# A change to a kernel

A Trainium2 kernel in raw Bass. Each change is traced through the code before it is run; then its result is given, and at the end why.

## The inputs

From the reference program:

~~~python
D_MODEL = 1024
BATCH = 1
SEQ = 512
DEPTH = 2
CHUNK = 64
Q_BLOCK = 128
HEAD_DIM = 64
HEADS_FOX = 6
HEADS_SB = 5
HEADS_DSA = 5
IDX_HEADS = 8
IDX_DIM = 64
DSA_TOPK_MAX = 256
D_FF = 4 * D_MODEL
PLE_DIM = 256
ROPE_THETA = 10000.0
LN_EPS = 1e-5
N_BRANCH = 3
NEG = -1e30
DEEPNORM_ALPHA = (2 * DEPTH) ** 0.25
DEEPNORM_BETA = (8 * DEPTH) ** -0.25
W_FOX = HEADS_FOX * HEAD_DIM
W_SB = HEADS_SB * HEAD_DIM
W_DSA = HEADS_DSA * HEAD_DIM
IN_SPLITS = (W_FOX, W_FOX, W_FOX, HEADS_FOX,
             W_SB, W_SB, W_SB,
             W_DSA, HEAD_DIM, HEAD_DIM,
             IDX_HEADS * IDX_DIM, IDX_DIM, IDX_HEADS,
             N_BRANCH * D_MODEL)
C_IN = sum(IN_SPLITS)
D_NSA = 512
D_LRU = 512
D_CONV = 512
D_MIX = D_NSA + D_LRU + D_CONV
N_HEADS = D_NSA // HEAD_DIM
N_KV = 2
N_REP = N_HEADS // N_KV
KV_W = N_KV * HEAD_DIM
L_CMP = 32
S_CMP = 16
CMP_HIDDEN = 256
L_SLC = 64
K_SEL = 16
WINDOW = 512
LRU_BLOCKS = 8
LRU_BLOCK_W = D_LRU // LRU_BLOCKS
LRU_CONV = 4
def setup_inputs(seed=0):
    out = dict(first_inputs(seed))
    for name, value in second_inputs(seed + 1).items():
        if name != "x":
            out[name + "_2"] = value
    return out
def setup_inputs(seed=0):
    import zlib
    import numpy as np
    out = dict(_drawn_inputs(seed))
    spreads = {}
    factors = {'b_forget': 2.748,
     'norm_g_2': 3.154,
     'b_gate_2': 22.011,
     'cmp_pos_2': 8.0,
     'lru_b_a_2': 25.983,
     'lru_b_i_2': 8.0,
     'conv_dw_b_2': 5.063,
     'conv_ln_g_2': 8.0,
     'conv_ln_b_2': 8.0,
     'final_g_2': 8.051,
     'lru_conv_b_2': 2.795}
    for name, (base, spread) in spreads.items():
        noise = np.random.default_rng([zlib.crc32(name.encode()), seed]).standard_normal(out[name].shape)
        drawn = base * np.exp(spread * noise) if base else spread * noise
        out[name] = __import__('jax').numpy.asarray(drawn.astype(out[name].dtype))
    for name, factor in factors.items():
        out[name] = (out[name] * factor).astype(out[name].dtype)
    return out
~~~

## The kernel

This version passes the check below. Parts that the changes do not touch are left out, as marked.

~~~python
from contextlib import ExitStack
import math
import numpy as np
import concourse.bass as bass
from concourse import mybir
F32 = mybir.dt.float32
F32R = mybir.dt.float32r
BF16 = mybir.dt.bfloat16
I32 = mybir.dt.int32
ALU = mybir.AluOpType
ACT = mybir.ActivationFunctionType
AX = mybir.AxisListType.X
# ... lines 13 to 16 left out
QB = SEQ // P
# ... lines 18 to 74 left out
def plan(nc, ctx):
    S = Plan()
    S.nc = nc
# ... lines 78 to 82 left out
    S.raw = [at(f"w_raw{s}", [P, W], F32, 4 * s) for s in range(SLOTS)]
    S.wh = [at(f"w_hi{s}", [P, W], F32R, 16 + 4 * s) for s in range(SLOTS)]
    S.wl = [at(f"w_lo{s}", [P, W], F32R, 32 + 4 * s) for s in range(SLOTS)]
    S.xh = at("x_hi", [P, KT * SEQ], F32R, 48)
    S.xl = at("x_lo", [P, KT * SEQ], F32R, 64)
    S.gates = at("gates", [P, 3 * KT * SEQ], F32, 80)
    S.ml = at("merged_lo", [P, KT * SEQ], F32R, 80)
    S.plep = at("ple_proj", [P, KT * SEQ], F32, 80)
    S.qkv = at("proj", [P, A_NPROJ * SEQ], F32, 96)
    S.t = at("ln_in", [P, KT * SEQ], F32, 96)
    S.yacc = at("ffn_sum", [P, KT * SEQ], F32, 96)
    S.praw = at("p_raw", [P, 2 * SEQ], F32, 112)
    S.ph = at("p_hi", [P, 2 * SEQ], F32R, 116)
    S.pl = at("p_lo", [P, 2 * SEQ], F32R, 120)
    S.r = [at(f"idx_relu{e}", [P, SEQ], F32, 96 + 2 * e) for e in range(2)]
    S.sacc = at("idx_sum", [P, 9 * P], F32, 100)
    S.nz = [at(f"neg_abs{e}", [P, n], F32, kb) for e, n, kb in ((0, 3 * P, WK + 16.5), (1, SEQ, 128))]
    S.score = at("idx_score", [P, 9 * P], F32, 140)
    S.dmask = at("sparse_mask", [P, 9 * P], BF16, 144.5)
    S.rh = at("rhs_hi", [P, KT * SEQ], F32R, 130)
    S.rl = at("rhs_lo", [P, KT * SEQ], F32R, 146)
    S.vt = at("v_tok", [P, QB * A_NVT * P], F32, 148)
    S.otok = at("o_tok", [P, QB * D], F32, 162)
    S.mh = at("merged_hi", [P, KT * SEQ], F32R, 162)
    S.cos = at("cos", [P, SEQ], F32, 178)
    S.sin = at("sin", [P, SEQ], F32, 180)
    S.con = at("constants", [P, C_N], F32, 182)
    S.ones = at("ones", [P, P], F32, 185.75)
    S.negones = at("neg_ones", [P, P], F32, 186.25)
    S.idb = at("ident_bf", [P, P], BF16, 186.75)
    S.causb = at("causal_bf", [P, P], BF16, 187)
    S.strictb = at("strict_bf", [P, P], BF16, 187.25)
    S.chunkb = at("chunk_bf", [P, P], BF16, 187.5)
    S.wk = [at(f"work{n}", [P, SEQ], F32, WK + 2 * n) for n in range(8)]
    S.sp = at("softplus_sum", [P, 11 * P], F32, WK + 6)
    S.stk_w = at("stick_weights", [P, 10 * P], F32, WK + 11.5)
    S.c = at("log_f_sum", [P, SEQ], F32, WK + 16)
# ... lines 120 to 123 left out
    S.prmA = small("params_a", DEPTH * PA_N)
    S.cur = small("params_cur", PA_N)
    S.nm = [small(f"neg_max{e}", 1) for e in range(4)]
    S.rs = [small(f"row_sum{e}", 1) for e in range(4)]
    S.rinv = [small(f"row_inv{e}", 1) for e in range(2)]
    S.top = [small(f"top8_{b}", 8) for b in range(3)]
    S.tick = small("tick", 32)
    S.eps = small("ln_eps", 1)
    S.spare = small("spare", 1)
    S.res = at("residual", [P, KT * SEQ], F32, 80)
    S.q = at("b_q", [P, 4 * SEQ], F32, 96)
    S.kv = {n: at(f"b_{n}", [P, SEQ], F32, 104 + 2 * i) for i, n in enumerate(("kc", "ks", "kw", "vc", "vs", "vw", "gl"))}
    S.vbd = at("cmp_values", [P, 2 * 4 * HD], F32, 110)
    S.vtok = {"s": at("b_vs_tok", [P, SEQ], F32, 174.75), "w": at("b_vw_tok", [P, SEQ], F32, 112)}
    S.gate = at("b_gate_tok", [P, QB * 3 * B_HEADS], F32, 116)
    S.cm = at("cmp_norm", [P, 2 * QB * B_HEADS], F32, 116.5)
    S.mnh, S.mnl = at("nsa_hi", [P, 4 * SEQ], F32R, 142), at("nsa_lo", [P, 4 * SEQ], F32R, 118)
    S.zl, S.zc, S.zn = (at(f"silu_z_{n}", [P, 4 * SEQ], F32, 118 + 8 * i) for i, n in enumerate(("lru", "conv", "nsa")))
    S.uc = at("glu_out", [P, 4 * UC_W], F32, 142)
    S.cpt = at("cmp_turned", [P, 2 * SEQ], F32, 150.5)
    S.cacc = at("conv_sum", [P, 4 * SEQ], F32, 150.5)
    S.up = at("lru_in", [P, 4 * UP_W], F32, 158.5)
    S.la = at("lru_log_a", [P, 4 * SEQ], F32, 158.5)
    S.xc = at("lru_conv", [P, 4 * SEQ], F32, 166.75)
    S.xch, S.xcl = at("lru_conv_hi", [P, 4 * SEQ], F32R, 142), at("lru_conv_lo", [P, 4 * SEQ], F32R, 158.5)
    S.hkh, S.hkl = (at(f"cmp_hid_k_{n}", [P, 2 * NB2], F32R, 176.75 + d) for n, d in (("hi", 0), ("lo", 0.5)))
    S.kcb = at("cmp_keys", [P, HD], F32, 177.75)
    S.blk = [at(f"cmp_blocks_{n}", [P, 16 * NB2], F32, WK + kb) for kb, n in ((4, "k"), (0, "v"))]
    S.blkl = [at(f"cmp_blocks_{n}_lo", [P, 16 * NB2], F32R, WK + kb) for kb, n in ((4, "k"), (0, "v"))]
    S.blkh = [at(f"cmp_blocks_{n}_hi", [P, 16 * NB2], F32R, kb) for kb, n in ((122, "k"), (118, "v"))]
    S.lri, S.lrt = at("lru_i", [P, 4 * SEQ], F32, 142), at("lru_tmp", [P, 4 * SEQ], F32, 166.75)
    S.lnsq = [S.kv["vc"], S.kv["vw"], S.kv["kc"], S.wk[1]]
    S.lnstd = S.kv["vw"]
    S.unh, S.unl = at("un_hi", [P, 4 * SEQ], F32R, WK + 8), at("un_lo", [P, 4 * SEQ], F32R, 150.5)
    S.hvh, S.hvl = at("cmp_hid_v_hi", [P, SEQ], F32R, WK + 2), at("cmp_hid_v_lo", [P, SEQ], F32R, 104)
    S.pos = at("positions", [P, SEQ], I32, 166.75)
    S.tab = [at(f"angle{n}", [P, SEQ], F32, 118 + 2 * n) for n in range(4)]
    S.prmB = at("params_b", [P, SEQ], F32, WK + 16)
    S.cmask = small("cmp_mask", QB * 32)
    S.curB = small("params_b_cur", PB_N)
    S.lam = [small(f"lam{n}", 4) for n in range(5)]
    S.rg = [small(f"gate_inv{e}", 1) for e in range(2)]
    S.eps2, S.halfpi, S.tiny = small("rms_eps", 1), small("half_pi", 1), small("tiny", 1)
    S.ps = [nc.alloc_psum_tensor(f"bank{n}", [P, SEQ], F32) for n in range(8)]
    S.X = S.ps[4:]
    S.cmx, S.csum = ([S.X[3][:, 256 + 32 * n + 16 * h:256 + 32 * n + 16 * h + 16] for h in range(2)] for n in range(2))
    def sem(name):
        return ctx.enter_context(nc.semaphore(name))
    def ring(name):
        return [sem(f"{name}{s}") for s in range(SLOTS)]
    S.raw_landed, S.hi_ready, S.lo_ready = ring("raw_landed"), ring("hi_ready"), ring("lo_ready")
    S.unit_done, S.bank_free = ring("unit_done"), ring("bank_free")
    S.sem = sem
    S.con_landed = sem("con_landed")
    S.x_ready = sem("x_ready")
    S.scaled = sem("scaled")
# ... lines 180 to 192 left out
    S.d_staged = sem("d_staged")
    S.stk_z = sem("stk_z")
    S.stk_na = sem("stk_na")
    S.stk_ln = sem("stk_ln")
    S.stk_sp = sem("stk_sp")
    S.stk_c = sem("stk_c")
    S.stk_a = sem("stk_a")
    S.stk_o = sem("stk_o")
    S.stk_oev = sem("stk_oev")
    S.ot_ready = sem("ot_ready")
    S.ot_hi = sem("ot_hi")
    S.ot_done = sem("ot_done")
    S.merge_x = sem("merge_x")
    S.merge_done = sem("merge_done")
    S.t_ready = sem("t_ready")
    S.ln_mean = sem("ln_mean")
    S.ln_off, S.ln_offsq, S.ln_v = sem("ln_off"), sem("ln_offsq"), sem("ln_v")
    S.ple_in, S.ple_out = sem("ple_in"), sem("ple_out")
    S.ln_d = sem("ln_d")
    S.norm_sq = sem("norm_sq")
    S.norm_var = sem("norm_var")
    S.norm_std = sem("norm_std")
    S.norm_y = sem("norm_y")
    S.norm_hi = sem("norm_hi")
    S.ffn_act = sem("ffn_act")
    S.ffn_h = sem("ffn_h")
    S.p_landed = sem("p_landed")
    S.p_ready = sem("p_ready")
    S.y_ready = sem("y_ready")
    S.out_done = sem("out_done")
    S.pb_landed = sem("pb_landed")
    S.ang_ready = sem("ang_ready")
    S.tab_ready = sem("tab_ready")
    S.res_ready = sem("res_ready")
    S.lam_in = sem("lam_in")
    S.lam_out = sem("lam_out")
    S.bvt_ready = sem("bvt_ready")
    S.bvt_done = sem("bvt_done")
    S.gl_done = sem("gl_done")
    S.gate_tanh = sem("gate_tanh")
    S.q0_zero = sem("q0_zero")
    S.b_rot_ready = sem("b_rot_ready")
    S.b_rope_done = sem("b_rope_done")
    S.xc_split = sem("xc_split")
    S.lru_ready = sem("lru_ready")
    S.lru_gate = sem("lru_gate")
    S.xc_free = sem("xc_free")
    S.a_ready = sem("a_ready")
    S.b2_ready = sem("b2_ready")
    S.beta_ready = sem("beta_ready")
    S.lru_scanned, S.lru_done = sem("lru_scanned"), sem("lru_done")
    S.blk_raw = [sem(f"blk_raw_{n}") for n in "kv"]
    S.blk_ready = sem("blk_ready")
    S.hid_act = sem("hid_act")
    S.hid_turned = sem("hid_turned")
    S.hid_split = sem("hid_split")
    S.kcb_ready = sem("kcb_ready")
    S.vbd_ready = sem("vbd_ready")
    S.cs_ready = sem("cs_ready")
    S.cexp_in = sem("cexp_in")
    S.cexp_out = sem("cexp_out")
    S.cp_ready = sem("cp_ready")
    S.cpt_ready = sem("cpt_ready")
    S.cpt_copied = sem("cpt_copied")
    S.dw_done, S.xc_hi = sem("dw_done"), sem("xc_hi")
    S.lc_done = sem("lc_done")
    S.cl_mean = sem("cl_mean")
    S.cl_d = sem("cl_d")
    S.cl_sq = sem("cl_sq")
    S.cl_var = sem("cl_var")
    S.cl_std = sem("cl_std")
    S.cl_y = sem("cl_y")
    S.cl_hi = sem("cl_hi")
    S.un_ready = sem("un_ready")
    S.first_out, S.first_added = sem("first_out"), sem("first_added")
    S.mc_y = sem("mc_y")
    S.mc_hi = sem("mc_hi")
    S.mc_ready = sem("mc_ready")
    S.mn_y = sem("mn_y")
    S.mn_hi = sem("mn_hi")
# ... lines 273 to 279 stand in the diff
class SoftmaxSems:
    def __init__(self, sem, stage):
        self.s = sem(f"{stage}_scores")
        self.max = sem(f"{stage}_max")
        self.p = sem(f"{stage}_probs")
        self.pt = sem(f"{stage}_turned")
        self.ptc = [sem(f"{stage}_turned_copied_{n}") for n in ("even", "odd")]
        self.o = sem(f"{stage}_out_ready")
        self.out = sem(f"{stage}_out_used")
class Step:
    def __init__(self, b, qk, v, norm, scale=None, ready=()):
        self.b = b
        self.ready = ready
        self.qk = qk
        self.v = v
        self.norm = norm
        self.scale = scale
def cols(t, j, n=SEQ, w=None):
    w = n if w is None else w
    return t[:, j * n:j * n + w] if isinstance(j, int) else t[:, bass.ds(j * n, w)]
def pe_unit(S, pe, u, g, out, rh, rl, ready=None, n0=0, bank=None):
    s = u % SLOTS
    pe.wait_ge(S.lo_ready[s], g + 1)
    pe.wait_ge(S.bank_free[s], g + 1 if bank is None else bank)
    for k in range(KT):
        if ready:
            pe.wait_ge(ready, n0 + k + 1)
        pe_tile(S, s, k, out, rh, rl, k, k == 0, k == KT - 1)
    return S.last
def pe_side_by_side(S, pe, us, g, rh, rl, ready, n0, banks=None, free=None):
    for k in range(KT):
        pe.wait_ge(ready, n0 + k + 1)
        for u in us:
            s = u % SLOTS
            if k == 0:
                pe.wait_ge(S.lo_ready[s], g + 1)
                pe.wait_ge(S.bank_free[s], banks[s] if banks else g + 1)
                if free:
                    free(s)
            pe_tile(S, s, k, S.ps[s][:, :], rh, rl, k, k == 0, k == KT - 1)
            if k == KT - 1:
                S.last.then_inc(S.unit_done[s], 1)
def pe_group(S, pe, u0, g, rh, rl, ready, n0, banks=None, wide=2, free=None):
    pe_side_by_side(S, pe, range(u0, u0 + wide), g, rh, rl, ready, n0, banks, free)
    for u in range(u0 + wide, u0 + SLOTS):
        if free:
            free(u % SLOTS)
        pe_unit(S, pe, u, g, S.ps[u % SLOTS][:, :], rh, rl,
                bank=banks[u % SLOTS] if banks else None).then_inc(S.unit_done[u % SLOTS], 1)
def pe_tile(S, s, w, out, rh, rl, k, first, last, lo=0, hi=P):
    nc = S.nc
    wh, wl = (t[s][lo:hi, w * P:(w + 1) * P] for t in (S.wh, S.wl))
    xh, xl = (t[lo:hi, k * SEQ:(k + 1) * SEQ] if isinstance(k, int) else t[lo:hi, bass.ds(k * SEQ, SEQ)] for t in (rh, rl))
    nc.tensor.matmul(out, wh, xh, start=first, stop=False)
    nc.tensor.matmul(out, wh, xl, start=False, stop=False)
    S.last = nc.tensor.matmul(out, wl, xh, start=False, stop=last)
def act_split(S, act, u, g):
    s = u % SLOTS
    act.wait_ge(S.raw_landed[s], 16 * (g + 2))
    S.nc.scalar.activation(S.wh[s][:, :], S.raw[s][:, :], ACT.Copy).then_inc(S.hi_ready[s], 1)
def sp_stream(S, sp, w_dram, groups):
    for s in range(SLOTS):
        sp.dma_start(S.raw[s][:, :], w_dram[s]).then_inc(S.raw_landed[s], 16)
    with sp.Fori(1, groups) as g:
        for s in range(SLOTS):
            sp.wait_ge(S.lo_ready[s], g)
            src = w_dram[bass.ds(g * SLOTS + s, 1), :, :].rearrange("a p n -> (a p) n")
            sp.dma_start(S.raw[s][:, :], src).then_inc(S.raw_landed[s], 16)
def pool_split(S, pool, s, g):
    pool.wait_ge(S.hi_ready[s], g + 1)
    S.nc.gpsimd.tensor_tensor(S.wl[s][:, :], S.raw[s][:, :], S.wh[s][:, :].bitcast(F32), ALU.subtract).then_inc(S.lo_ready[s], 1)
def pool_program(S, pool):
    nc = S.nc
    def splits(n, first):
        with pool.Fori(0, n) as g:
            for s in range(SLOTS):
                pool_split(S, pool, s, first + g)
    splits(DEPTH * A_GROUPS, 0)
    for L in range(DEPTH):
        first = B_BD // SLOTS
# ... lines 360 to 383 left out
def turned(S, n):
    return (S.X[2], S.ps[2])[n % 2]
def out_of(S, n):
    return (S.X[3], S.ps[3])[n % 2][:, 0:HD]
def attn_pe(S, pe, Z, n0, steps, ident, fill=None):
# ... lines 389 to 399 left out
    def turn(n):
        pe.wait_ge(Z.p, n0 + n + 1)
        if n >= 2:
            pe.wait_ge(Z.ptc[n % 2], n0 + n // 2 * 2)
        o = turned(S, n)
        for k in range(steps[n].b + 1):
            m = nc.tensor.transpose(o[:, k * P:(k + 1) * P], S.wk[4 + n % 2][:, k * P:(k + 1) * P], ident)
        m.then_inc(Z.pt, 1)
# ... lines 408 to 410 left out
    for n in range(N):
# ... lines 412 to 419 left out
        pe.wait_ge(Z.ptc[n % 2], n0 + n // 2 * 2 + 2)
# ... lines 421 to 426 left out
def attn_copy_turned(S, Z, eng, op, n0, n, steps):
    eng.wait_ge(Z.pt, n0 + n + 1)
# ... lines 429 to 431 left out
    op(S.wk[6 + n % 2][:, 0:w], turned(S, n)[:, 0:w]).then_inc(Z.ptc[n % 2], 2)
def attn_act(S, act, Z, n0, steps, after=None):
    nc = S.nc
    N = len(steps)
    def exps(n):
        act.wait_ge(Z.max, n0 + n + 1)
        if n >= 2:
            act.wait_ge(Z.pt, n0 + n - 1)
# ... lines 440 to 445 left out
    for n in range(N):
        if n % 2:
            attn_copy_turned(S, Z, act, lambda o, i: nc.scalar.activation(o, i, ACT.Copy), n0, n, steps)
# ... lines 449 to 452 left out
def attn_dve(S, dve, Z, n0, steps, after=None):
# ... lines 454 to 459 left out
    def store(n):
        nc.vector.reciprocal(S.rinv[n % 2][:, :], S.rs[n % 4][:, :])
        dve.drain()
        if steps[n].scale:
            steps[n].scale(n)
# ... lines 465 to 522 left out
def stk_bank(S, m):
    return (S.X[0], S.X[1], S.X[3], S.ps[2])[m % QB]
# ... lines 525 to 671 left out
def ln_act(S, act, n0, t, g, b, between=None):
    nc = S.nc
    for j in range(KT):
        act.wait_ge(S.norm_y, n0 * KT + j + 1)
        for o in (seq(S.xh, j), S.wk[4 + j % 4][:, :]):
            m = nc.scalar.activation(o, seq(t, j), ACT.Identity, scale=S.cur[:, g + j:g + j + 1], bias=S.cur[:, b + j:b + j + 1])
# ... lines 678 to 680 left out
def ln_last_act(S, act, n0, t, g, b):
    for j in range(KT):
# ... lines 683 to 685 left out
        scale, bias = S.cur[:, g + j:g + j + 1], S.cur[:, b + j:b + j + 1]
        S.nc.scalar.activation(S.wk[4 + j % 4][:, :], seq(t, j), ACT.Square, scale=scale, bias=bias).then_inc(S.norm_sq, 1)
        S.nc.scalar.activation(seq(S.res, j), seq(t, j), ACT.Identity, scale=scale, bias=bias)
# ... lines 689 to 723 left out
def gate_fill(S, pe, L, i, first, tiles):
    for x in tiles:
# ... lines 726 to 731 left out
        pe_tile(S, s, k, S.ps[u % 2][:, :], S.xh, S.xl, k, k == 0, k == KT - 1)
# ... lines 733 to 742 left out
def a_tensor(S, pe):
    nc = S.nc
    ident = S.con[:, C_ID:C_ID + P]
    for L in range(DEPTH):
# ... lines 747 to 750 left out
        for u in (24, 25):
            pe_unit(S, pe, u, G(u), S.ps[u % SLOTS][:, :], S.xh, S.xl).then_inc(S.unit_done[u % SLOTS], 1)
# ... lines 753 to 809 left out
        with pe.Fori(0, 2) as i:
            pe.wait_ge(S.ot_done, (L + 1) * KT)
            for jj in range(4):
# ... lines 813 to 818 left out
                for k in range(3):
                    pe_tile(S, s, k, S.ps[s][:, :], S.rh, S.rl, k, k == 0, k == 2)
# ... lines 821 to 827 left out
        ln_units_pe(S, pe, L * 2, S.t_ready, L * KT, S.t,
                    lambda x: pe_unit(S, pe, A_OUT + x, G(A_OUT + x), S.ps[(A_OUT + x) % SLOTS][:, :], S.mh, S.ml,
# ... lines 830 to 839 left out
        for u in (A_PLE, A_PLE + 1):
# ... lines 841 to 844 left out
            for o in range(4):
                if u > A_PLE:
                    ple_free(0, o)
                for k in range(2):
                    pe_tile(S, s, 2 * o + k, S.ps[o][:, :], S.ph, S.pl, k, k == 0, k == 1)
# ... lines 850 to 863 left out
        ln_units_pe(S, pe, L * 2 + 1, S.y_ready, L * KT + 2, S.yacc,
                    lambda x: pe_unit(S, pe, A_PG + x, G(A_PG + x), S.ps[(A_PG + x) % SLOTS][:, :], S.xh,
                                      S.xl).then_inc(S.unit_done[(A_PG + x) % SLOTS], 1))
def a_scalar(S, act, T):
    nc = S.nc
    def take(u, g, out, func, banks=SLOTS):
        s = u % SLOTS
        act.wait_ge(S.unit_done[s], g + 1)
        nc.scalar.activation(out, S.ps[u % banks][:, :], func).then_inc(S.bank_free[s], 1)
        act_split(S, act, u, g)
    for s in range(SLOTS):
        act.wait_ge(S.raw_landed[s], 16)
        nc.scalar.activation(S.wh[s][:, :], S.raw[s][:, :], ACT.Copy).then_inc(S.hi_ready[s], 1)
    for L in range(DEPTH):
        G = lambda u, i=0: L * A_GROUPS + u // SLOTS + i
        with act.Fori(0, 6) as i:
            for u in range(SLOTS):
                take(u, G(u, i), cols(S.qkv, i * SLOTS + u), ACT.Copy)
        for u in (24, 25):
            take(u, G(u), cols(S.qkv, u), ACT.Copy)
        vt = S.vt[:, :].rearrange("p (t c) -> p t c", t=QB)
        for v in range(A_NVT):
            act.wait_ge(S.vt_ready, L * A_NVT + v + 1)
            nc.scalar.activation(vt[:, :, v * P:(v + 1) * P], S.X[2 + v % 2][:, :].rearrange("p (t c) -> p t c", t=QB),
                                 ACT.Copy).then_inc(S.vt_done, 1)
# ... lines 889 to 894 left out
        def gate_take(j):
            u = A_GATE + j
            take(u, G(u), cols(S.gates, j), ACT.Copy, 2)
# ... lines 898 to 912 left out
        def fox_stage(e, i):
            src = S.qkv[64 * e:64 * e + 64, :]
            for t, u in ((e, A_FQ), (2 + e, A_FK)):
                nc.scalar.activation(S.wk[t][0:64, :], cols2(src, u * SEQ, i, SEQ, SEQ), ACT.Copy).then_inc(S.fox_staged, 1)
# ... lines 917 to 941 left out
        for i in range(2):
            act.wait_ge(S.stk_oev, L * 5 + i * 2 + 1)
            nc.scalar.activation(S.wk[2][:, :], cols(S.qkv, i + A_SK), ACT.Copy).then_inc(S.s_staged, 1)
            for e in range(2):
                r = slice(64 * e, 64 * e + 64)
                nc.scalar.activation(S.wk[e][r, :], cols2(S.qkv[r, :], A_SQ * SEQ, i, SEQ, SEQ), ACT.Copy).then_inc(S.s_staged, 1)
            stk_act(S, act, (L * 5 + i * 2) * QB, 2, lambda m: stk_gates(STK_FILL[i], 8, m))
        stk_act(S, act, (L * 5 + 4) * QB, 1, lambda m: stk_gates(STK_FILL[2], 4, m))
        for i in range(2):
            act.wait_ge(S.stk_oev, L * 5 + 6)
            for e in range(2):
                r = slice(64 * e, 64 * e + 64)
                nc.scalar.activation(S.wk[e][r, :], cols2(S.qkv[r, :], A_DQ * SEQ, i, SEQ, SEQ), ACT.Copy).then_inc(S.d_staged, 1)
# ... lines 955 to 958 left out
        for k in range(KT):
            act.wait_ge(S.ot_ready, L * KT + k + 1)
            nc.scalar.activation(S.rh[:, k * SEQ:(k + 1) * SEQ], S.X[k % 4][:, :], ACT.Copy).then_inc(S.ot_hi, 1)
        with act.Fori(0, 2) as i:
            for jj in range(4):
                for d in range(3):
                    t = cols(S.gates, i * SLOTS + d * KT + jj)
                    m = nc.scalar.activation(t, t, ACT.Tanh, scale=0.5)
# ... lines 967 to 986 left out
        def ple_take(d, o):
# ... lines 988 to 992 left out
            nc.scalar.activation(cols(S.plep, 4 * d + o), S.ps[o][:, :], ACT.Copy).then_inc(S.ple_out if o < 3 else S.bank_free[s], 1)
# ... lines 994 to 999 left out
        def ffn(q):
            with act.Fori(0, 2) as i:
                for j in range(SLOTS):
# ... lines 1003 to 1006 left out
                    nc.scalar.activation(S.wk[j % 2][:, :], S.ps[s][:, :], ACT.Relu).then_inc(S.bank_free[s], 1)
# ... lines 1008 to 1020 left out
        if L == DEPTH - 1:
            act.wait_ge(S.ang_ready, 1)
            nc.scalar.activation(S.sin[:, :], S.tab[2][:, :], ACT.Sin)
            nc.scalar.activation(S.cos[:, :], S.tab[3][:, :], ACT.Sin, scale=-1.0, bias=S.halfpi[:, :]).then_inc(S.tab_ready, 1)
        ffn(3)
        for x in range(KT):
# ... lines 1027 to 1030 left out
            nc.scalar.activation(S.wk[4 + x % 2][:, :], S.ps[s][:, :], ACT.Tanh, scale=0.5).then_inc(S.bank_free[s], 1)
# ... lines 1032 to 1077 left out
def a_vector(S, dve):
    nc = S.nc
    for L in range(DEPTH):
# ... lines 1081 to 1152 left out
        with dve.Fori(0, 2) as i:
            for jj in range(4):
# ... lines 1155 to 1159 left out
                nc.vector.scalar_tensor_tensor(out=a, in0=cols(S.gates, i * 4 + jj), scalar=1.0, in1=S.ps[s][:, :],
# ... lines 1161 to 1179 left out
        for x in range(KT):
# ... lines 1181 to 1184 left out
            nc.vector.scalar_tensor_tensor(out=t, in0=seq(S.xh, x).bitcast(F32), scalar=ALPHA,
                                           in1=S.ps[s][:, :], op0=ALU.mult, op1=ALU.add).then_inc(S.bank_free[s], 1)
# ... lines 1187 to 1197 left out
        def ffn(q):
# ... lines 1199 to 1206 left out
            with dve.Fori(0, 2) as i:
                for j in range(SLOTS):
# ... lines 1209 to 1212 left out
                    nc.vector.tensor_tensor(y, y, S.ps[s][:, :], ALU.add).then_inc(S.bank_free[s], 1)
# ... lines 1214 to 1254 left out
def rms_act(S, act, n0):
    rms_root(S, act, n0)
    for j in range(KT):
        act.wait_ge(S.norm_y, norm(n0) * KT + j + 1)
        S.nc.scalar.activation(seq(S.xh, j), S.wk[4 + j % 4][:, :], ACT.Copy).then_inc(S.norm_hi, 1)
# ... lines 1260 to 1274 left out
def partner(S, u):
    s = u % SLOTS
    return S.ps[s - 2] if u < B_OUTL else S.X[(0, 2, 3, 0)[s]]
def pairs_pe(S, pe, L, u, rh, rl, k0, ready=None, n0=0):
    s = u % SLOTS
    pe.wait_ge(S.lo_ready[s], GB(L, u) + 1)
    pe.wait_ge(S.bank_free[s], BF(L, u))
    if u < B_OUTL:
        pe.wait_ge(S.bank_free[s - 2], BF(L, B_OUTL + s - 2))
    if u == B_OUTN + 3:
        pe.wait_ge(S.bank_free[0], BF(L, B_OUTN) + 1)
    for o, bank in ((0, S.ps[s]), (1, partner(S, u))):
        for k in range(4):
            if ready:
                pe.wait_ge(ready, n0 + k + 1)
            pe_tile(S, s, 4 * o + k, bank[:, :], rh, rl, k0 + k, k == 0, k == 3)
    S.last.then_inc(S.unit_done[s], 1)
class HeadPair:
    def __init__(self, S, n):
        t, r = divmod(n, 2 * QB)
        self.t, (self.b, self.branch) = t, divmod(r, 2)
        self.w = (self.b + 1) * P
        self.key, self.value = ((S.kv["ks"], S.vtok["s"]), (S.kv["kw"], S.vtok["w"]))[self.branch]
        self.bank = (S.ps[3], S.X[3])[t % 2]
        self.probs, self.turned = ((S.wk[4:6], S.wk[6:8]), (S.wk[0:2], S.wk[2:4]))[n % 2]
NPAIR = 4 * QB * 2
def nsa_pe(S, pe, L, ident, fill):
    nc = S.nc
    Z, p0 = S.nsa, L * NPAIR
    half = lambda e: slice(64 * e, 64 * e + 64)
    def scores(n):
        h = HeadPair(S, n)
        if n >= 1:
            pe.wait_ge(Z.p, 2 * (p0 + n))
        for e in range(2):
            nc.tensor.matmul(S.X[e][:, 0:h.w], S.q[half(e), h.t * SEQ + h.b * P:h.t * SEQ + h.w], h.key[half(e), 0:h.w],
                             start=True, stop=False, skip_group_check=True)
        for e in range(2):
            nc.tensor.matmul(S.X[e][:, h.b * P:h.w], S.idb[:, :], S.causb[:, :], start=False, stop=True,
                             skip_group_check=True).then_inc(Z.s, 1)
    def turn(n):
        h = HeadPair(S, n)
        if n == 0:
            pe.wait_ge(S.mc_y, L * 4 + 4)
        for c in Z.ptc:
            pe.wait_ge(c, p0 + n)
        for e in range(2):
            pe.wait_ge(S.nsa_scaled, 2 * (p0 + n) + e + 1)
            for k in range(h.b + 1):
                m = nc.tensor.transpose((S.X[2], S.ps[2])[e][:, k * P:(k + 1) * P], h.probs[e][:, k * P:(k + 1) * P], ident)
            m.then_inc(Z.pt, 1)
    def values(n):
        h = HeadPair(S, n)
        if n % (2 * QB) == 0 and h.t >= 2:
            pe.wait_ge(S.mn_y, L * 4 + h.t - 1)
        for c in Z.ptc:
            pe.wait_ge(c, p0 + n + 1)
        terms = []
        if h.branch == 0:
            c0 = lambda e: (2 * h.b + e) * P
            terms.append(lambda e: (S.vbd[:, (4 * e + h.t) * HD:(4 * e + h.t + 1) * HD], S.cpt[:, c0(e):c0(e) + P]))
        for k in range(h.b + 1):
            terms.append(lambda e, k=k: (h.value[:, k * P + e * HD:k * P + (e + 1) * HD], h.turned[e][:, k * P:(k + 1) * P]))
        for x, term in enumerate(terms):
            for e in range(2):
                v, p = term(e)
                m = nc.tensor.matmul(h.bank[half(e), h.b * P:h.w], v, p, start=(h.branch == 0 and x == 0),
                                     stop=(h.branch == 1 and x == len(terms) - 1), skip_group_check=True)
        m.then_inc(Z.o, 1)
    scores(0)
    for n in range(NPAIR):
        if n + 1 < NPAIR:
            scores(n + 1)
        fill(2 * n)
        turn(n)
        fill(2 * n + 1)
        values(n)
def nsa_act(S, act, L, after):
    nc = S.nc
    Z, p0 = S.nsa, L * NPAIR
    def exps(n):
        h = HeadPair(S, n)
        for e in range(2):
            act.wait_ge(Z.max, 2 * (p0 + n) + e + 1)
            if n >= 2:
                act.wait_ge(Z.pt, 2 * (p0 + n - 2) + e + 1)
# ... lines 1361 to 1378 stand in the diff
    Z, p0 = S.nsa, L * NPAIR
    def rowmax(n):
        h = HeadPair(S, n)
        for e in range(2):
            dve.wait_ge(Z.s, 2 * (p0 + n) + e + 1)
            nc.vector.tensor_reduce(S.nm[2 * (n % 2) + e][:, :], S.X[e][:, 0:h.w], AX, ALU.max, negate=True).then_inc(Z.max, 1)
    def share(n, e):
        h = HeadPair(S, n)
        dve.wait_ge(Z.p, 2 * (p0 + n) + e + 1)
# ... lines 1388 to 1411 stand in the diff
    o, kk = divmod(k, 4)
    g = GB(L, B_OUTL, i)
    if n == 0:
        if i == 0:
            pe.wait_ge(S.lru_done, L + 1)
        else:
            pe.wait_ge(S.mc_ready, L * 4 + 5)
    if k == 0:
        pe.wait_ge(S.lo_ready[j], g + 1)
        pe.wait_ge(S.first_added, L * 8 + i * 4 + j + 1)
    if k == 4:
        pe.wait_ge(S.bank_free[(j - 1) % SLOTS], BF(L, B_OUTL + j - 1, i) + 1 if j else BF(L, B_OUTL + 3, i))
    pe_tile(S, j, k, S.ps[o][:, :], S.xh, S.xl, i * 4 + kk, kk == 0, kk == 3)
    if k == 3:
        S.last.then_inc(S.first_out, 1)
    if k == KT - 1:
        S.last.then_inc(S.unit_done[j], 1)
def out_add(S, dve, L, i, j, o):
    if o == 0:
        dve.wait_ge(S.first_out, L * 8 + i * 4 + j + 1)
    else:
        dve.wait_ge(S.unit_done[j], GB(L, B_OUTL, i) + 1)
    r = seq(S.res, 2 * j + o)
    S.nc.vector.tensor_tensor(r, r, S.ps[o][:, :], ALU.add).then_inc(S.bank_free[j] if o else S.first_added, 1)
def rope_tiles(S):
    return [S.kv[n][:, :] for n in ("kc", "ks", "kw")] + [seq(S.q, t) for t in range(4)]
NROPE = 7
def b_tensor(S, pe):
    nc = S.nc
    ident = S.con[:, C_ID:C_ID + P]
    for j in range(KT):
        rms_pe(S, pe, 0, j)
    for L in range(DEPTH):
        def dense(u):
            pe_unit(S, pe, u, GB(L, u), S.ps[u % SLOTS][:, :], S.xh, S.xl,
                    bank=BF(L, u)).then_inc(S.unit_done[u % SLOTS], 1)
        def turn_v(n, bank):
            for t in range(QB):
                m = nc.tensor.transpose(bank[:, t * P:(t + 1) * P], S.kv[("vs", "vw", "gl")[n]][:, t * P:(t + 1) * P], ident)
            m.then_inc(S.bvt_ready, 1)
        def rot(n):
            if n >= 2:
                pe.wait_ge(S.b_rope_done, L * NROPE + n - 1)
            nc.tensor.matmul(S.X[3 - n % 2][:, :], S.con[:, C_ROT:C_ROT + P], rope_tiles(S)[n], start=True,
                             stop=True).then_inc(S.b_rot_ready, 1)
        def cmp1(u, kv, q, out):
            s = u % SLOTS
            pe.wait_ge(S.lo_ready[s], GB(L, u) + 1)
            for k in range(4):
                lp = 4 * q + k
                wh, wl = (t[s][:, k * 256:(k + 1) * 256] for t in (S.wh, S.wl))
                bh, bl = (t[kv][:, lp * NB2:(lp + 1) * NB2] for t in (S.blkh, S.blkl))
                o = out[0:NB2, 0:256]
                nc.tensor.matmul(o, bh, wh, start=(lp == 0), stop=False)
                nc.tensor.matmul(o, bl, wh, start=False, stop=False)
                m = nc.tensor.matmul(o, bh, wl, start=False, stop=(lp == 15))
            m.then_inc(S.unit_done[s], 1)
        def turn_hidden(n, kv):
            pe.wait_ge(S.hid_act, L * 2 + n + 1)
            for m in range(2):
                mm = nc.tensor.matmul(S.X[2 + kv][:, m * HD:m * HD + NB2],
                                      S.wk[0][0:NB2, kv * 256 + m * P:kv * 256 + (m + 1) * P], ident[0:NB2, 0:NB2],
                                      start=True, stop=True, skip_group_check=True)
            mm.then_inc(S.hid_turned, 1)
        with pe.Fori(0, 5) as i:
            pe_group(S, pe, 0, GB(L, 0, i), S.xh, S.xl, S.x_ready, KT * 2 * DEPTH + L * KT,
                     [BF(L, s, i) for s in range(SLOTS)])
        dense(20)
        pe.wait_ge(S.bank_free[B_G % SLOTS], BF(L, B_G) + 1)
        turn_v(0, S.X[2])
        turn_v(1, S.X[3])
        dense(21)
        pe.wait_ge(S.bvt_done, L * 2 + 1)
        turn_v(2, S.X[2])
        dense(22)
        pe.wait_ge(S.bvt_done, L * 2 + 2)
        rot(0)
        dense(B_ZC[0])
        pe.wait_ge(S.gl_done, L + 1)
        rot(1)
# ... lines 1492 to 1496 left out
        for q in range(4):
            cmp1(B_CMPV + q, 1, q, S.ps[0])
        pe.wait_ge(S.bank_free[B_ZC[2] % SLOTS], BF(L, B_ZC[2]) + 1)
        pe.wait_ge(S.dw_done, L + 1)
        for t in range(4):
            m = nc.tensor.matmul(S.ps[1][:, :], S.ones[:, :], seq(S.cacc, t), start=(t == 0), stop=(t == 3))
        m.then_inc(S.cl_mean, 1)
        dense(B_ZC[3])
        dense(B_ZL[0])
        s = B_BD % SLOTS
        pe.wait_ge(S.lo_ready[s], GB(L, B_BD) + 1)
        pe.wait_ge(S.lc_done, L * 4 + 4)
        for t in range(4):
            pe.wait_ge(S.xc_split, L * 4 + t + 1)
            if t == 1:
                pe.wait_ge(S.hid_act, L * 2 + 1)
                pe.wait_ge(S.cl_d, L * 4 + 4)
            if t >= 2:
                pe.wait_ge(S.lru_gate, L * 4 + t - 1)
            for d, bank in enumerate((S.ps[0], S.ps[1]) if t % 2 else (S.X[0], S.X[1])):
                pe_tile(S, s, 2 * t + d, bank[:, :], S.xch, S.xcl, t, True, True)
            S.last.then_inc(S.lru_ready if t < 3 else S.unit_done[s], 1)
        pe.wait_ge(S.b_rope_done, L * NROPE + 2)
        rot(3)
        rot(4)
        pe.wait_ge(S.blk_ready, L * 2 + 2)
        pe.wait_ge(S.lru_gate, L * 4 + 4)
        for q in range(4):
            if q == 2:
                for t in range(4):
                    pe.wait_ge(S.cl_sq, L * 4 + t + 1)
                    m = nc.tensor.matmul(S.X[1][:, :], S.ones[:, :], S.lnsq[t][:, :], start=(t == 0), stop=(t == 3))
                m.then_inc(S.cl_var, 1)
            cmp1(B_CMPK + q, 0, q, S.X[0])
        dense(B_ZL[1])
        rot(5)
        rot(6)
        dense(B_ZL[2])
        pe.wait_ge(S.b_rope_done, (L + 1) * NROPE)
        turn_hidden(0, 1)
        turn_hidden(1, 0)
        dense(B_ZL[3])
        dense(B_ZN[0])
        s = B_CMP2 % SLOTS
        pe.wait_ge(S.lo_ready[s], GB(L, B_CMP2) + 1)
        pe.wait_ge(S.hid_split, L * 2 + 2)
        for m in range(2):
            wh, wl = (t[s][:, m * P:(m + 1) * P] for t in (S.wh, S.wl))
            bh, bl = (t[:, m * NB2:(m + 1) * NB2] for t in (S.hkh, S.hkl))
            for i, (a, b) in enumerate(((wh, bh), (wh, bl), (wl, bh))):
                mm = nc.tensor.matmul(S.X[2][:, P:P + NB2], a, b, start=(m == 0 and i == 0), stop=(m == 1 and i == 2),
                                      skip_group_check=True)
        mm.then_inc(S.unit_done[s], 1)
        s = (B_CMP2 + 1) % SLOTS
        pe.wait_ge(S.lo_ready[s], GB(L, B_CMP2 + 1) + 1)
        for g in range(2):
            for m in range(2):
                wh, wl = (t[s][:, m * P:m * P + HD] for t in (S.wh, S.wl))
                bh, bl = (t[:, (2 * m + g) * P:(2 * m + g + 1) * P] for t in (S.hvh, S.hvl))
                for i, (a, b) in enumerate(((bh, wh), (bh, wl), (bl, wh))):
                    mm = nc.tensor.matmul(S.X[3][:, P + g * HD:P + (g + 1) * HD], a, b, start=(m == 0 and i == 0),
                                          stop=(m == 1 and i == 2), skip_group_check=True)
        mm.then_inc(S.unit_done[s], 1)
        dense(B_ZN[1])
        pe.wait_ge(S.kcb_ready, L + 1)
        pe.wait_ge(S.cl_y, L * 4 + 4)
        for b in range(QB):
            for t in range(B_REP):
                o = S.X[b // 2][:, (b % 2) * 256:(b % 2 + 1) * 256].rearrange("p (g t n) -> p g t n", g=2, t=B_REP)[:, :, t, :]
                mm = nc.tensor.matmul(o, S.q[:, t * SEQ + b * P:t * SEQ + (b + 1) * P],
                                      S.kcb[:, :].rearrange("p (g n) -> p g n", g=2), start=True, stop=True, skip_group_check=True)
            if b % 2:
                mm.then_inc(S.cs_ready, 1)
        dense(B_ZN[2])
        dense(B_ZN[3])
        for u in (B_PW2, B_PW2 + 1):
            pairs_pe(S, pe, L, u, S.unh, S.unl, 0, S.un_ready, L * 4)
        pe.wait_ge(S.vbd_ready, L + 1)
        for h in range(2):
            pe.wait_ge(S.cp_ready, L * 2 + h + 1)
            for k in range(4):
                mm = nc.tensor.transpose(S.X[2 + h][:, k * P:(k + 1) * P], S.wk[2 + h][:, k * P:(k + 1) * P], ident)
# ... lines 1579 to 1584 stand in the diff
                if x >= 0:
                    rms_pe(S, pe, L + 1, x)
        rms_pe(S, pe, L + 1, KT - 2)
        rms_pe(S, pe, L + 1, KT - 1)
def b_scalar(S, act, T):
    nc = S.nc
    def take(L, u, i, out, func, **kw):
        s = u % SLOTS
        act.wait_ge(S.unit_done[s], GB(L, u, i) + 1)
        nc.scalar.activation(out, S.ps[s][:, :], func, **kw).then_inc(S.bank_free[s], 1)
        act_split(S, act, u, GB(L, u, i))
    def used(L, u, i=0):
        act.wait_ge(S.unit_done[u % SLOTS], GB(L, u, i) + 1)
        act_split(S, act, u, GB(L, u, i))
    for L in range(DEPTH):
        rms_act(S, act, L)
        act.wait_ge(S.x_ready, KT * (1 + 2 * DEPTH) + L * KT)
        act.wait_ge(S.lam_in, L + 1)
        nc.scalar.activation(S.lam[0][:, :], S.lam[0][:, :], ACT.Exp).then_inc(S.lam_out, 1)
        for j in range(SLOTS):
            c = j * UC_W + CONV_K - 1
            take(L, B_GA[j], 0, S.uc[:, c:c + SEQ], ACT.Copy, scale=0.5)
            take(L, B_GB[j], 0, S.wk[4 + j][:, :], ACT.Tanh, scale=0.5)
        for j in range(SLOTS):
            c = j * UP_W + LRU_K - 1
            take(L, B_U + j, 0, S.up[:, c:c + SEQ], ACT.Copy)
        for j, name in enumerate(("kc", "ks", "kw", "vc", "vs", "vw")):
            take(L, B_KV + j, 0, S.kv[name][:, :], ACT.Copy)
        take(L, B_G, 0, S.kv["gl"][:, :], ACT.Tanh, scale=0.5, bias=S.curB[:, PB_BG:PB_BG + 1])
        def cut_blocks(kv, name):
            for g in range(2):
                for l2 in range(2):
                    src = S.kv[name][64 * g:64 * g + 64, :]
                    o = S.blk[kv][64 * l2:64 * l2 + 64, :].rearrange("p (a g n) -> p a g n", a=16, g=2)[:, :, g, :]
                    for half in range(2):
                        i = src[:, 16 * half:16 * half + 16 * NBLK].rearrange("p (n a l) -> p a n l", a=8, l=2)[:, :, :, l2]
                        m = nc.scalar.activation(o[:, 8 * half:8 * half + 8, :], i, ACT.Copy)
            m.then_inc(S.blk_raw[kv], 1)
        def hidden(kv, bank):
            nc.scalar.activation(S.wk[0][0:NB2, kv * 256:(kv + 1) * 256], bank[0:NB2, 0:256], ACT.Silu).then_inc(S.hid_act, 1)
        def z(units, tiles, j):
            take(L, units[j], 0, seq(tiles, j), ACT.Silu)
        def turned_v(n):
            act.wait_ge(S.bvt_ready, L * 3 + n + 1)
            nc.scalar.activation(S.vtok["sw"[n]][:, :], S.X[2 + n][:, :], ACT.Copy).then_inc(S.bvt_done, 1)
        take(L, B_Q, 0, seq(S.q, 0), ACT.Copy, scale=HD ** -0.5)
        take(L, B_Q + 1, 0, seq(S.q, 1), ACT.Copy, scale=HD ** -0.5)
        turned_v(0)
        turned_v(1)
        cut_blocks(1, "vc")
        for j in (2, 3):
            take(L, B_Q + j, 0, seq(S.q, j), ACT.Copy, scale=HD ** -0.5)
        z(B_ZC, S.zc, 0)
        act.wait_ge(S.b_rope_done, L * NROPE + 1)
        cut_blocks(0, "kc")
        z(B_ZC, S.zc, 1)
        z(B_ZC, S.zc, 2)
        for q in range(3):
            used(L, B_CMPV + q)
        act.wait_ge(S.unit_done[(B_CMPV + 3) % SLOTS], GB(L, B_CMPV + 3) + 1)
        hidden(1, S.ps[0])
        used(L, B_CMPV + 3)
        for t in range(4):
            act.wait_ge(S.lc_done, L * 4 + t + 1)
            nc.scalar.activation(seq(S.xch, t), seq(S.xc, t), ACT.Copy).then_inc(S.xc_hi, 1)
        z(B_ZC, S.zc, 3)
        for t in range(4):
            act.wait_ge(S.cl_d, L * 4 + t + 1)
            nc.scalar.activation(S.lnsq[t][:, :], seq(S.cacc, t), ACT.Square).then_inc(S.cl_sq, 1)
        z(B_ZL, S.zl, 0)
        for t in range(4):
            if t < 3:
                act.wait_ge(S.lru_ready, L * 3 + t + 1)
            else:
                act.wait_ge(S.unit_done[B_BD % SLOTS], GB(L, B_BD) + 1)
            a, i = (S.ps[0], S.ps[1]) if t % 2 else (S.X[0], S.X[1])
            nc.scalar.activation(seq(S.la, t), a[:, :], ACT.Tanh, scale=0.5, bias=S.curB[:, PB_BA + t:PB_BA + t + 1])
            nc.scalar.activation(seq(S.lri, t), i[:, :], ACT.Tanh, scale=0.5,
                                 bias=S.curB[:, PB_BI + t:PB_BI + t + 1]).then_inc(S.lru_gate, 1)
        act.drain()
        for t in range(4):
            lam = S.curB[:, PB_LAM + t:PB_LAM + t + 1]
            nc.scalar.activation(seq(S.la, t), seq(S.la, t), ACT.Identity, scale=lam, bias=lam)
# ... lines 1668 to 1675 left out
        nc.scalar.activation(S.lnstd[:, :], S.X[1][:, :], ACT.Sqrt, scale=2.0, bias=S.eps2[:, :]).then_inc(S.cl_std, 1)
        z(B_ZL, S.zl, 1)
        nc.scalar.activation(S.la[:, :], S.la[:, :], ACT.Exp, scale=-1.0)
# ... lines 1679 to 1686 left out
        for t in range(4):
            nc.scalar.activation(seq(S.unh, t), seq(S.cacc, t), ACT.Copy).then_inc(S.cl_hi, 1)
# ... lines 1689 to 1700 left out
        for h in range(2):
            act.wait_ge(S.cpt_ready, L * 2 + h + 1)
            nc.scalar.activation(S.cpt[:, h * SEQ:(h + 1) * SEQ], S.X[2 + h][:, :], ACT.Copy).then_inc(S.cpt_copied, 1)
        def mix_hi(k):
            act.wait_ge(S.mn_y, L * 4 + k + 1)
            nc.scalar.activation(seq(S.mnh, k), seq(S.zn, k), ACT.Copy).then_inc(S.mn_hi, 1)
# ... lines 1707 to 1714 left out
        for t in range(4):
            act.wait_ge(S.mc_y, L * 4 + t + 1)
            nc.scalar.activation(seq(S.xh, 4 + t), seq(S.zc, t), ACT.Copy).then_inc(S.mc_hi, 1)
# ... lines 1718 to 1751 left out
def b_vector(S, dve):
# ... lines 1753 to 1755 left out
    for L in range(DEPTH):
# ... lines 1757 to 1799 left out
        nc.vector.tensor_scalar(S.gate[:, :].rearrange("p (b c) -> p b c", b=QB),
# ... lines 1801 to 1836 left out
        for t in range(4):
            stt(out=seq(S.cacc, t), in0=S.ps[1][:, :], scalar=-2.0, in1=seq(S.cacc, t), op0=ALU.mult, op1=ALU.add).then_inc(S.cl_d, 1)
# ... lines 1839 to 1912 left out
        for h in range(2):
# ... lines 1914 to 1922 left out
            gate = S.gate[:, 48 * h:48 * h + 48].rearrange("p (r c) -> p r c", c=3)[:, :, 0]
            share = S.cm[:, 32 + 16 * h:48 + 16 * h]
            nc.vector.tensor_tensor(share, sm, gate, ALU.mult)
# ... lines 1926 to 1928 left out
        for d in range(2):
# ... lines 1930 to 1932 left out
            nc.vector.tensor_tensor(seq(S.zc, 2 * d), seq(S.zc, 2 * d), S.ps[s][:, :], ALU.mult).then_inc(S.mc_y, 1)
# ... lines 1934 to 1936 left out
        def mix(k):
            dve.wait_ge(S.nsa.o, L * NPAIR + 8 * (k + 1))
            nc.vector.tensor_tensor(seq(S.zn, k), seq(S.zn, k), (S.ps[3], S.X[3])[k % 2][:, :], ALU.mult).then_inc(S.mn_y, 1)
# ... lines 1940 to 1956 left out
        for j in range(4):
            s = (B_OUTN + j) % SLOTS
            dve.wait_ge(S.unit_done[s], GB(L, B_OUTN + j) + 1)
            nc.vector.tensor_tensor(seq(S.res, 2 * j), seq(S.res, 2 * j), S.ps[s][:, :], ALU.add).then_inc(S.res_ready, 1)
# ... lines 1961 to 1975 left out
def setup_vector(S, dve):
    nc = S.nc
    prime(S, dve, [(b, 1) for b in S.bank_free] + [(S.stk_oev, 1), (S.first_added, 1), (S.mc_ready, 1), (S.merge_x, 2), (S.ffn_h, 2), (S.y_ready, 2),
# ... lines 1979 to 2149 left out
~~~

## The check

Each version is built for the chip and then run in the instruction-level simulator with its race detector on. The run must end, and the outputs must be finite and agree with the reference within bounds. A version can fail by a data race, a semaphore race, a deadlock, NaN or inf, wrong values, a read of memory that it has not written, or a refusal by the build. The simulator fills memory that was never written with NaN and refuses most reads of bytes that still belong to an earlier tile.

## Change 1, to the kernel above

~~~diff
--- before.py
+++ after.py
@@ -273,7 +273,7 @@
     S.mn_ready = sem("mn_ready")
     S.y_done = sem("y_done")
     S.nsa = SoftmaxSems(sem, "nsa")
-    S.nsa_share, S.nsa_scaled = sem("nsa_share"), sem("nsa_scaled")
+    S.nsa_scaled = sem("nsa_scaled")
     S.fox = SoftmaxSems(sem, "fox")
     S.dsa = SoftmaxSems(sem, "dsa")
     return S
@@ -1361,18 +1361,18 @@
             x = 2 * (n % 2) + e
             nc.scalar.activation(h.probs[e][:, 0:h.w], S.X[e][:, 0:h.w], ACT.Exp, bias=S.nm[x][:, :],
                                  accum_out=S.rs[x][:, :]).then_inc(Z.p, 1)
-    def scale(n):
+    def copy(n):
         h = HeadPair(S, n)
         for e in range(2):
-            act.wait_ge(S.nsa_share, 2 * (p0 + n) + e + 1)
-            t = h.probs[e][:, 0:h.w]
-            nc.scalar.activation(t, t, ACT.Copy, scale=S.rg[e][:, :]).then_inc(S.nsa_scaled, 1)
+            act.wait_ge(Z.pt, 2 * (p0 + n) + e + 1)
+            if n >= 2:
+                act.wait_ge(Z.o, p0 + n - 1)
+            nc.scalar.activation(h.turned[e][:, 0:h.w], (S.X[2], S.ps[2])[e][:, 0:h.w], ACT.Copy).then_inc(Z.ptc[e], 1)
     exps(0)
-    scale(0)
     for n in range(NPAIR):
         if n + 1 < NPAIR:
             exps(n + 1)
-            scale(n + 1)
+        copy(n)
         after(n)
 def nsa_dve(S, dve, L, after):
     nc = S.nc
@@ -1388,24 +1388,18 @@
         nc.vector.reciprocal(S.rg[e][:, :], S.rs[2 * (n % 2) + e][:, :])
         dve.drain()
         c = h.b * 3 * B_HEADS + e * 12 + h.t * 3 + 1 + h.branch
-        m = nc.vector.tensor_scalar(S.rg[e][:, :], S.rg[e][:, :], S.gate[:, c:c + 1], None, ALU.mult)
-        m.then_inc(S.nsa_share, 1)
-    def copy(n, e):
-        h = HeadPair(S, n)
-        dve.wait_ge(Z.pt, 2 * (p0 + n) + e + 1)
-        if n >= 2:
-            dve.wait_ge(Z.o, p0 + n - 1)
-        nc.vector.tensor_copy(h.turned[e][:, 0:h.w], (S.X[2], S.ps[2])[e][:, 0:h.w]).then_inc(Z.ptc[e], 1)
+        nc.vector.tensor_scalar(S.rg[e][:, :], S.rg[e][:, :], S.gate[:, c:c + 1], None, ALU.mult)
+        dve.drain()
+        t = h.probs[e][:, 0:h.w]
+        nc.vector.tensor_scalar(t, t, S.rg[e][:, :], None, ALU.mult).then_inc(S.nsa_scaled, 1)
     rowmax(0)
     for e in range(2):
         share(0, e)
     for n in range(NPAIR):
         if n + 1 < NPAIR:
             rowmax(n + 1)
-        for e in range(2):
-            if n + 1 < NPAIR:
+            for e in range(2):
                 share(n + 1, e)
-            copy(n, e)
         after(n)
 def out_fill(S, pe, L, i, n):
     j, k = divmod(n, KT)
@@ -1579,6 +1573,7 @@
             mm.then_inc(S.cpt_ready, 1)
         pe.wait_ge(S.cpt_copied, L * 2 + 2)
         nsa_pe(S, pe, L, ident, lambda n: out_fill(S, pe, L, n // 32, n % 32))
+        pe.wait_ge(S.first_added, L * 8 + 9)
         for j in range(4):
             pairs_pe(S, pe, L, B_OUTN + j, S.mnh, S.mnl, 0, None if j else S.mn_ready, L * 4)
             for x in range(2 * j - 2, 2 * j):
~~~

### Trace

1. The hunks in order.
 - `S.nsa_share` goes and `S.nsa_scaled` stays.
 - `nsa_act`: `scale` is replaced by `copy(n)`. It waits on `Z.pt` and `Z.o`, reads `S.X[2]` and `S.ps[2]`, writes `h.turned[e]` and increments `Z.ptc[e]`.
 - `nsa_dve`: `share` scales `h.probs[e]` in place after a second drain and increments `nsa_scaled`. The DVE `copy` is gone, along with its `Z.pt` and `Z.o` waits.
 - `b_tensor`: PE gains `pe.wait_ge(S.first_added, L * 8 + 9)` before the `B_OUTN` units.

2. Names and counts. The removed code held the only printed uses of `nsa_share`. `nsa_scaled` still rises by 2 per pair, now from DVE alone, and `turn` waits for `2 * (p0 + n) + e + 1`. For n=0, e=1, L=0 that is 2; for n=31 it is 64; L=1 starts at p0=32 and waits for 65 first. `ptc[e]` rises by 1 per pair from ACT alone. `turn(n)` wants `p0 + n` and `values(n)` wants `p0 + n + 1`, so n=0 needs 0 and then 1. Each semaphore keeps a single producer in the printed loop, and no wait can be met by a foreign increment there.

3. Operand rules. ACT reads fp32 PSUM and writes fp32 SBUF, which the Trainium skill's PSUM page allows. The DVE `tensor_scalar` has one SBUF tensor and a `[P, 1]` pointer scalar, the same form as the gate multiply above it. Its output is exactly its input range, so there is no partial overlap for a two-port mode to upset.

4. Is `rg[e]` read stale? The Trainium skill's vector page warns that a `[P,1]` value used as the next instruction's scalar is read stale without a wait. Sequence: `reciprocal`, `dve.drain()`, gate multiply, `dve.drain()`, scaling. Both dependences have a drain between them. For reuse, `share(n+1, 0)` rewrites `rg[0]` after the two drains inside `share(n, 1)`, and `share(n+1, 1)` rewrites `rg[1]` after those of `share(n+1, 0)`.

5. `probs`, with two sets: even n uses `wk[4:6]`, odd n `wk[0:2]`. `exps(n)` writes and increments `Z.p`; `share` waits for `2 * (p0 + n) + e + 1` and scales in place; `turn` waits on `nsa_scaled`; `exps(n+2)` waits `Z.pt` for pair n. So ACT write, DVE write, PE read and the next ACT write form a chain. `rs` follows it too: `reciprocal` of pair n precedes `nsa_scaled`, hence `Z.pt`, hence `exps(n+2)`.

6. The removed `nsa_share` wait also ordered `exps(1)` after earlier DVE work. What replaces it? `exps(1)` waits `Z.max` for pair 1, and `rowmax(1)` stands after `share(0, 0)` and `share(0, 1)` with their drains. `nm` is safe as well: `rowmax(n+2)` waits on scores issued after `Z.p` of pair n+1.

7. `turned`: even n `wk[6:8]`, odd n `wk[2:4]`. ACT `copy(0)` has no `Z.o` wait. Could earlier DVE or PE users of those tiles still be live? It waits `Z.pt`, issued after `turn(0)` saw `nsa_scaled`, which follows the earlier DVE stream; the transposes that read `wk[2 + h]` precede it on PE. At n=2 the wait is `Z.o >= p0 + 1`, meaning `values(0)` has finished with `wk[6:8]`. At n=31 it is `p0 + 30`, which covers `values(29)`.

8. PSUM banks. `turn(n)` writes `X[2]` and `ps[2]` only after both `ptc` show copy n-1 done. While PE fills `ps[2]` for e=1, ACT may read `X[2]`, a different bank. Scores in `X[0]`, `X[1]` are held by `Z.p`, and `Z.p` follows `Z.max`. `values` in `ps[3]`/`X[3]` is held by `mn_y` for t=2 and t=3. No pair of engines shares a bank unguarded here.

9. What else did the DVE-raised `ptc` order? PE used to learn of DVE progress through it, `out_add` in `after` included. Inside the fills, `ps[0]` has `first_added` at k=0 and `ps[1]` has `bank_free` at k=4. After the last pair, `pairs_pe(B_OUTN)` can write `ps[0]`, last read by `out_add` of i=1, j=3, o=0. The new wait covers it: `first_added` is primed to 1 and gains 8 a layer, so L=0 reaches 9 and L=1 reaches 17. For `ps[1]`, the last `out_add` waits on `unit_done` from fill 63, which PE issues after `turn(31)`; the old DVE `copy(31)` came before `after(31)`, so `ptc` never covered that read. Its order must come through `mn_ready`, unchanged by the diff; the lines that raise `mn_ready` are left out.

10. Deadlock, first trips. ACT: `exps(0)`, `exps(1)`, `copy(0)`. `exps(1)` needs `rowmax(1)`, which needs `scores(1)`, which needs `Z.p` of pair 0: available. `copy(0)` needs `turn(0)`, hence fill 0 and `nsa_scaled` of 0, which DVE raises before its loop. In a middle trip n, ACT has done `exps(n+1)`, so DVE can finish `share(n+1)` and `after(n)`; PE's `turn(n)` needs `ptc` n-1, from ACT's previous trip. In the last trip, `copy(31)` needs `turn(31)`, whose scaling was done in DVE trip 30.

11. Could `after` close a cycle? ACT now waits for fill 2n before `after(n)`; before, it did not. So a weight split that fill 2n needs must come before ACT's `after(n)`. For i=1 unit j, the slot frees at pair 4j+3 (`unit_done` at k=7) and the split is needed at pair 16+4j: for j=0, 3 against 16. The schedule itself is left out, but that window is 13 pairs wide. DVE adds needed by fill 2n already had to precede old `copy(n)`, so they sit in `after(n-1)` or earlier. `mix(k)` on DVE needs `values(8k+7)`, hence ACT `copy(8k+7)`, which precedes ACT's own `after`. A `mix_hi` wait there is therefore met too.

12. Weighing. No value changes: the same share multiplies the same probabilities before the transposes. The riskiest new access is the `B_OUTN` write to `ps[0]` once `ptc` no longer implies DVE progress, and `pe.wait_ge(S.first_added, L * 8 + 9)` closes it. The remaining doubt lies in the omitted `after` callbacks. The forecast is a pass.

Verdict before the run: it passes the check (chance of passing: 84 in 100).

### Result

The version passed the check. It also gave the right result on a Trainium2 chip.

## Why change 1 passed

A near version failed with a data race:

~~~text
PsumBankConflict: PSUM bank conflict (core 0): PE WRITE(bank0) and the earlier DVE READ(bank0) both use PSUM bank 0, partitions 0-31, and nothing orders them: the earlier instruction is DVE instruction #1960 and engine PE is only synchronized with DVE instructions through #1959.
Prior Instruction I-18219 : DVE TensorTensor wait:S[first_out]>=8 out=[dt.float32@residual_122_set+3072:[[4096, 128], [1, 512]]] in=[dt.float32@residual_122_set+3072:[[4096, 128], [1, 512]], dt.float32@bank0_set:[[512, 128], [1, 512]]] op=AluOpType.add  update:S[first_added]++1
[cut]
~~~

From that version to this one:

~~~diff
--- before.py
+++ after.py
@@ -1574,4 +1574,5 @@
         pe.wait_ge(S.cpt_copied, L * 2 + 2)
         nsa_pe(S, pe, L, ident, lambda n: out_fill(S, pe, L, n // 32, n % 32))
+        pe.wait_ge(S.first_added, L * 8 + 9)
         for j in range(4):
             pairs_pe(S, pe, L, B_OUTN + j, S.mnh, S.mnl, 0, None if j else S.mn_ready, L * 4)
~~~

The place most easily broken is bank 0 at the handover from the last `out_fill` to `B_OUTN`.

In the older kernel DVE's `copy` raised `ptc`. `values(31)` waited for `copy(31)`, which followed earlier `after` calls on DVE, and so carried `out_add` progress to PE. Now ACT raises `ptc`; PE's newest news of DVE is `nsa_scaled` for pair 31, raised in DVE trip 30 before `after(30)`.

The near version lacks only `pe.wait_ge(S.first_added, L * 8 + 9)`. Its message names a DVE add waiting for `first_out` >= 8, which is `out_add` with L=0, i=1, j=3, o=0 (0+4+3+1). PE was synchronized only through DVE #1959, likely the last scaling of pair 31; the add is #1960. The message does not give PE's instruction; it is likely the first `B_OUTN` matmul, whose k=0 wait asks `mn_ready` for only `L * 4` + 1.

`first_added` is primed to 1 and gains 8 a layer, so 9 and then 17 mean that the last add from bank 0 is done.

The deciding rule, from the message and the PSUM skill page, is that two engines' accesses to one bank and quadrant must be ordered. The older kernel's order is read from the code; no run of it is shown here.

The trace in hindsight. The forecast was right. Step 9 decided it: it saw that moving `ptc` off DVE removed PE's knowledge of `out_add`, and recounted the new wait as 9 and 17, which fits the near version's message for layer 0: the add it names is the eighth, and the prime makes 9. One clause is false: step 11's "before, it did not". In the older kernel ACT's `scale(n + 1)` waited for `share(n + 1, 1)`, which stood on DVE behind `copy(n, 0)` and its `Z.pt` wait for the first half of `turn(n)`. So up to n=30 ACT already waited for fill 2n before `after(n)`, and only the last trip's wait is new; the step's conclusion stands. Step 9's order for bank 1, "must come through `mn_ready`", is an inference resting on left-out lines; step 11 also rests on the left-out `after` schedules. The pass settles both doubts for the simulator, and the chip run gave the right result. Step 11's window recounts: fill 8j+7 is pair 4j+3, fill 32+8j is pair 16+4j, 13 apart.

To carry over. When a copy that raises a semaphore moves to another engine, list what the waiter learned about the old engine's other work, and check that each later PSUM bank reuse is still ordered after that work, by its own wait or by another that covers it.
